# A change to a kernel

A Trainium2 kernel in raw Bass. Each change is traced through the code before it is run; then its result is given, and at the end why.

## The inputs

From the reference program:

~~~python
D_MODEL = 1024
BATCH = 1
SEQ = 512
DEPTH = 2
CHUNK = 64
HEAD_DIM = 64
MIX_WIDTH = D_MODEL
N_HEADS_TOTAL = MIX_WIDTH // HEAD_DIM
SWA_HEADS = N_HEADS_TOTAL // 2
SWA_KV_HEADS = SWA_HEADS // 4
FOX_HEADS = N_HEADS_TOTAL // 4
MLSTM_HEADS = N_HEADS_TOTAL - SWA_HEADS - FOX_HEADS
SWA_Q = SWA_HEADS * HEAD_DIM
SWA_KV = SWA_KV_HEADS * HEAD_DIM
FOX_W = FOX_HEADS * HEAD_DIM
MLSTM_W = MLSTM_HEADS * HEAD_DIM
IN_WIDTH = SWA_Q + 2 * SWA_KV + 3 * FOX_W + FOX_HEADS + 4 * MLSTM_W + 2 * MLSTM_HEADS
WINDOW = 128
WIN_CHUNKS = WINDOW // CHUNK
QBLK = 128
D_FF = 4 * D_MODEL
ROPE_THETA = 10000.0
EPS = 1e-6
SB_HEADS = 4
MLA_HEADS = 4
RWKV_HEADS = 8
SB_WIDTH = SB_HEADS * HEAD_DIM
MLA_WIDTH = MLA_HEADS * HEAD_DIM
RWKV_WIDTH = RWKV_HEADS * HEAD_DIM
MIX_WIDTH_2 = SB_WIDTH + MLA_WIDTH + RWKV_WIDTH
MLA_Q_LORA = 192
MLA_KV_LORA = 128
MLA_NOPE_DIM = 64
MLA_ROPE_DIM = 32
MLA_V_DIM = HEAD_DIM
RWKV_DECAY_LORA = 64
RWKV_AAA_LORA = 64
RWKV_GATE_LORA = 128
def setup_inputs(seed=0):
    out = dict(first_inputs(seed))
    for name, value in second_inputs(seed + 1).items():
        if name != "x":
            out[name + "_2"] = value
    return out
def setup_inputs(seed=0):
    import zlib
    import numpy as np
    out = dict(_drawn_inputs(seed))
    spreads = {}
    factors = {'norm1': 2.889,
     'swa_q_norm': 8.0,
     'swa_k_norm': 8.0,
     'swa_sinks': 8.0,
     'fox_q_norm': 8.0,
     'fox_k_norm': 8.0,
     'mlstm_i_bias': 64.0,
     'mlstm_out_norm': 6.944,
     'mla_q_norm_2': 8.0,
     'mla_kv_norm_2': 8.0,
     'rwkv_w2_2': 4.65,
     'rwkv_a0_2': 7.136,
     'rwkv_gn_g_2': 8.0,
     'rwkv_gn_b_2': 21.49,
     'ffn_conv_b_2': 8.0}
    for name, (base, spread) in spreads.items():
        noise = np.random.default_rng([zlib.crc32(name.encode()), seed]).standard_normal(out[name].shape)
        drawn = base * np.exp(spread * noise) if base else spread * noise
        out[name] = __import__('jax').numpy.asarray(drawn.astype(out[name].dtype))
    for name, factor in factors.items():
        out[name] = (out[name] * factor).astype(out[name].dtype)
    return out
~~~

## The kernel

This version passes the check below. Parts that the changes do not touch are left out, as marked.

~~~python
import numpy as np
import concourse.bass as bass
from concourse import mybir
from collections import namedtuple
from contextlib import ExitStack
NEG = -1.0e30
EPS = 1e-6
A_QK, A_G = 1664, 2572
ALPHA = 4 ** 0.25
CW = {}
def _lay(table, names):
    at = 0
# ... lines 13 to 88 left out
NPA = _lay(PA, [("qkg", 1152), ("sink", 8), ("gb", 12), ("on", 256)])
PB = {}
NPB = _lay(PB, [("w0", 512), ("gng", 512), ("gnb", 512), ("w2a2", 512), ("g2", 512), ("uq0", 384), ("uq1", 384),
                ("ukv", 512)])
PS = {}
NPS = _lay(PS, [("n1_0", 8), ("n1_1", 8), ("n2_0", 8), ("n2_1", 8)] + [
    (f"{n}_{l}", w) for l in (0, 1) for n, w in
# ... lines 96 to 119 left out
def split_plan():
# ... lines 121 to 128 left out
    for i in range(n_all):
# ... lines 130 to 133 left out
        elif i in (first_group(2) + 4, first_group(3) + 4):
            ring, turn = [0, 1], 0
        elif i in (first_group(2) + 12, first_group(3) + 12):
# ... lines 137 to 139 left out
        while len(slot) < min(i + n, allowed[i]):
# ... lines 141 to 205 left out
def turns(*strands):
    strands = list(strands)
    while strands:
# ... lines 209 to 215 left out
SINGLE = ("a_own cst idn psm ea ev fb fba fbv fence fe_c fe_d fe_e fe_g fe_k fe_p fe_r fe_t fg fra "
          "fv g_own gt gtr ha1 hd hh hi hl hp ht la lg ln ln_m ln_r lo lp lq lr lt lv ml_a ml_g ml_i "
          "ml_p ml_v ml_w ml_x mm n_rs n_sq n_ss n_t n_z nr out par po_a po_b po_g po_m po_z qa qt qv rs rw_a "
          "rw_l rw_q rw_t sc_k sc_p sc_y sq ss st_c st_d st_e st_l st_o st_s st_t st_x st_y st_z st_za "
          "t_rs t_sq t_ss uh ul v_own xadd ").split()
FOUR = ("at_e at_n at_o at_pa at_pv at_s at_t at_y pr_a pr_g pr_p pr_q pr_v x ").split()
TWO = ("raw ").split()
def program(nc, ap):
# ... lines 224 to 226 left out
    with ctx:
# ... lines 228 to 242 left out
        P = sb("P", max(NPA, NPB))
# ... lines 244 to 250 left out
        psum = ctx.enter_context(nc.psum_tensor("PS", [128, 4096], f32))
# ... lines 252 to 258 left out
        def C(n, a=0, b=None):
            o, w = CW[n]
            return CST[:, o + a:o + (w if b is None else b)]
# ... lines 262 to 265 left out
        def par(tab, t, n, a=0, b=None):
            o, w = tab[n]
            return t[:, o + a:o + (w if b is None else b)]
# ... lines 269 to 276 left out
        def bank(i, w=512):
            return psum[:, i * 512:i * 512 + w]
# ... lines 279 to 309 left out
        for name_, w_ in (("g0", 48), ("g1", 48), ("g2", 48), ("lfF", 16), ("ig", 16), ("lfM", 16), ("F", 16),
                          ("bb", 16), ("gt", 16), ("Gs", 32), ("AMs", 32), ("e", 16), ("mE", 16), ("cm", 16),
                          ("aT", 16), ("am", 16), ("wa", 16), ("M", 36), ("so", 32), ("sl", 32), ("wa8", 16),
# ... lines 313 to 340 left out
        def swa(n, p):
# ... lines 342 to 348 left out
            return Unit(4, 256, k0, 256, score, val,
                        YA[:, n, 256 * p:256 * p + 256].rearrange("p (h d) -> p h d", d=64),
                        par(PA, P, "sink", 4 * p, 4 * p + 4), None, None, n)
# ... lines 352 to 369 left out
        YB = SC[:, 8192:12288].rearrange("p (t c) -> p t c", t=4)
        SQ = R[:, 7168:9216].rearrange("p (c s) -> p c s", c=4)
        F_ = R[:, 0:7168].rearrange("p (c s) -> p c s", c=14)
# ... lines 373 to 399 left out
        def bufs(i, u):
            return buf_b(i) if u.fq is None and u.sink is None else buf_a(i)
        WD, GD = F_[:, 12, :], F_[:, 13, :]
# ... lines 403 to 411 left out
        ROOT, SQUARES, ROOT_ = SM[0:8, 64:576], KKv[0:8, 0, :], KKv[0:8, 1, :]
        wide01 = [LN[:, i * 512:(i + 1) * 512] for i in (0, 1, 4)] + [R[:, 10240:10752]] + \
                 [LN[:, i * 512:(i + 1) * 512] for i in (2, 3)] + \
                 [R[:, 7168 + i * 512:7680 + i * 512] for i in range(6)]
        wide23 = [R[:, 4096 + i * 512:4608 + i * 512] for i in range(5)] + \
                 [R[:, 10752 + i * 512:11264 + i * 512] for i in range(3)] + \
                 [SC[:, 4096 + i * 512:4608 + i * 512] for i in range(4)]
        rk = {}
        for j_, name_ in enumerate("XT XN T1 LT PT QT".split()):
# ... lines 421 to 429 stand in the diff
            return a.rearrange("p (g x) -> p g x", g=2)
        def g8(a):
            return a.rearrange("p (q s) -> p q s", q=8)
        def g24(a):
            return a.rearrange("p (g c s) -> p g c s", g=2, c=4)
        def of_tile(f, t):
            return f[:, :, t * 128:(t + 1) * 128].rearrange("p c (g s) -> p g c s", g=2)
        def m8(n):
            return mid(C(n), 8)
        def m24(n):
            return C(n).unsqueeze(1).unsqueeze(1).to_broadcast([128, 2, 4, 64])
        def pair_bank(b, o):
            p = psum[:, b * 512:b * 512 + 1024].rearrange("p (g c s) -> p g c s", g=2, c=8)
            return p[:, :, o // 64:o // 64 + 4, :]
        def pair_bank2(b, o):
            return psum[:, b * 512:b * 512 + 1024].rearrange("p (g x) -> p g x", g=2)[:, :, o:o + 256]
        def tensor(pe):
# ... lines 447 to 451 left out
            def mm(out, l_, r_, start=True, stop=True):
                return pe.matmul(out, l_, r_, start=start, stop=stop)
# ... lines 454 to 467 left out
            def transposed(src, ready):
                at["h2"] = n("h2", 8) - 8
                for t in range(4):
                    for c in range(8):
                        if t == 0:
                            bank_free(c)
                        if c == 0:
                            pe.wait_ge(*ready(t))
# ... lines 476 to 483 left out
            def chunk(key, ng, acts, form, banks, w=512, kt=(4, 4), freed=None):
                kbase, total = 0, sum(kt)
                for g in range(ng):
# ... lines 487 to 490 left out
                    for b in range(4):
# ... lines 492 to 511 left out
                        elif b == 3:
# ... lines 513 to 518 left out
            def by_tiles(key, acts, banks, kt, freed):
                i = at["group"]
                at["group"] += 2
                for b in range(4):
                    bank_free(banks[b])
                    sl = slice(b * 128, (b + 1) * 128)
                    for g in range(2):
# ... lines 526 to 537 left out
                        elif b == 3:
# ... lines 539 to 614 left out
            def attend(i, u):
                b0, b1 = 2 * i, 2 * i + 1
                ps = u.scores(i)
                if ("at", i) in n:
                    pe.wait_ge(s.at_y[i], n["at", i])
# ... lines 620 to 622 left out
                if u.sink is not None:
                    for h in (0, 2):
                        add_mask(ps[:, h:h + 2, :], mid(mask("swa", u.k0), 2), True)
                for h in (0, 2, 1, 3) if u.sink is not None else range(u.nh):
                    l_, r_ = u.score(h)
                    ins = pe.matmul(ps[:, h, :], l_, r_, start=u.sink is None, stop=u.sink is not None,
                                    skip_group_check=True)
                    if u.sink is None:
# ... lines 631 to 640 left out
                for g in range(0, len(blocks), 4):
                    b = (b0, b1)[(g // 4) % 2]
# ... lines 643 to 656 left out
                for h in range(u.nh):
                    for b in range(nb):
                        q = h * nb + b
                        ins = mm(bank(b0)[:, h * 64:(h + 1) * 64], PT[:, q * 128:(q + 1) * 128], u.val(h, b), b == 0,
                                 b == nb - 1)
                ins.then_inc(s.at_o[i], 1)
                yield
                yield
            def strand(i, units, lag=0):
                for _ in range(lag):
                    yield
                for u in units:
                    while u.fq is not None and "fox" not in flags:
# ... lines 670 to 676 stand in the diff
                pe.wait_ge(s.hd, 3 * l + 2)
                for t in range(4):
                    for u in range(t + 1):
                        ins = mm(bank(6)[:, t * 4:t * 4 + 4], C("U") if u == t else C("ones"),
                                 sm_at["lfF"][:, u * 4:u * 4 + 4], u == 0, u == t)
                ins.then_inc(s.hp, 1)
                n("hp")
                yield
                pe.wait_ge(s.hd, 3 * l + 3)
# ... lines 686 to 696 left out
                yield from mlstm(l)
# ... lines 698 to 833 left out
            def latent(l):
# ... lines 835 to 842 left out
                for t in range(4):
# ... lines 844 to 849 left out
                    mm(bank(b, 384), CQ[:, 0, ts_], par(PB, P, "uq0"), True, False)
                    mm(bank(b, 384), CQ[0:64, 1, ts_], par(PB, P, "uq1")[0:64, :], False, True).then_inc(s.lq, 1)
                    if t >= 2:
                        pe.wait_ge(s.lv, n("lv"))
                    mm(bank(6 + t % 2), CQ[:, 2, ts_], par(PB, P, "ukv")).then_inc(s.lp, 1)
# ... lines 855 to 876 left out
            def features(l):
                while "sb" not in flags:
                    yield
                pe.wait_ge(s.st_y, n["st_y"])
                for c in range(4):
                    mm(bank(c), par(PB, P, "w2a2")[64:128, c * 128:(c + 1) * 128],
# ... lines 883 to 889 left out
                for t in range(4):
                    pe.wait_ge(s.rw_a, 4 * l + t + 1)
                    mm(bank(t), WD[0:64, t * 128:(t + 1) * 128], par(PB, P, "w2a2")[0:64, :]).then_inc(s.fe_p, 1)
# ... lines 893 to 900 left out
                while "keys" not in flags:
# ... lines 902 to 913 left out
                while "mla" not in flags:
# ... lines 915 to 935 left out
                flags["feat"] = True
                yield
            def turned(c, src, b, sem):
                for t in range(4):
                    ins = tr(bank(b)[:, t * 128:(t + 1) * 128], src[:, c, t * 128:(t + 1) * 128])
                ins.then_inc(sem, 1)
            def by_chunk(b, lq, rq):
                for q in range(8):
                    for ch in range(2):
                        rr = slice(64 * ch, 64 * ch + 64)
# ... lines 946 to 952 stand in the diff
                def held(f):
                    return lambda q, rr: f[rr, q % 4, t * 128 + (q // 4) * 64:t * 128 + (q // 4) * 64 + 64]
                def tokens(f):
                    return lambda q, rr: f[rr, t * 512 + hq(q):t * 512 + hq(q) + 64]
                def pairs(o, lv, rv):
                    for c in range(4):
                        for g, ch in ((0, 0), (1, 1), (0, 1), (1, 0)):
                            rows, ts_ = slice(64 * g, 64 * g + 64), slice(t * 128 + 64 * ch, t * 128 + 64 * ch + 64)
                            ins = mm(bank(b0 + g)[64 * ch:64 * ch + 64, o + c * 64:o + (c + 1) * 64], lv[rows, c, ts_],
                                     rv[rows, c, ts_])
                    return ins
                def by_features(o, *operands):
                    for c in range(4):
                        for n_, (lq, rq) in enumerate(operands):
                            for g, ch in ((0, 0), (1, 1), (0, 1), (1, 0)):
                                rr, q = slice(64 * ch, 64 * ch + 64), 4 * g + c
                                ins = pe.matmul(bank(b0 + ch)[64 * g:64 * g + 64, o + c * 64:o + (c + 1) * 64],
                                                lq(q, rr), rq(q, rr), start=(n_ == 0), stop=(n_ == len(operands) - 1),
                                                skip_group_check=True)
                    return ins
                TM, MV = held(KKv), held(kF)
# ... lines 974 to 980 stand in the diff
                pe.wait_ge(s.pr_a[t], 11 * l + 1)
                pe.wait_ge(s.pr_v[t], 10 * l + 1)
                pairs(0, kF, KKv)
                pairs(256, AAv, rF).then_inc(s.pr_p[t], 1)
                yield
                pe.wait_ge(s.pr_v[t], 10 * l + 2)
                pairs(0, kF, rF).then_inc(s.pr_p[t], 1)
                yield
                pe.wait_ge(s.pr_v[t], 10 * l + 3)
                by_chunk(b1, cols(T1), tokens(VT)).then_inc(s.pr_q[t], 1)
                for lev in range(5):
# ... lines 992 to 994 left out
                    by_chunk(b0, TM, cols(XN)).then_inc(s.pr_q[t], 1)
                    yield
                    pe.wait_ge(s.pr_a[t], 11 * l + 3 + lev)
                    if lev < 4:
                        by_chunk(b1, cols(XT), cols(T1)).then_inc(s.pr_p[t], 1)
                    by_chunk(b0, cols(T1), cols(XT)).then_inc(s.pr_p[t], 1)
                    yield
                pe.wait_ge(s.pr_v[t], 10 * l + 8)
                by_chunk(b1, cols(XT), tokens(AT)).then_inc(s.pr_q[t], 1)
                by_chunk(b0, cols(XT), MV).then_inc(s.pr_q[t], 1)
                yield
                pe.wait_ge(s.pr_a[t], 11 * l + 9)
# ... lines 1007 to 1009 left out
                pe.wait_ge(s.pr_a[t], 11 * l + 10)
                by_features(0, (TM, cols(PT))).then_inc(s.pr_p[t], 1)
                yield
                pe.wait_ge(s.pr_v[t], 10 * l + 10)
                for q in range(8):
                    for n_, (lq, rq) in enumerate(((cols(PT), MV), (cols(QM_), tokens(VT)))):
                        for ch in range(2):
                            rr = slice(64 * ch, 64 * ch + 64)
                            ins = pe.matmul(bank(b0)[rr, hq(q):hq(q) + 64], lq(q, rr), rq(q, rr), start=(n_ == 0),
                                            stop=(n_ == 1), skip_group_check=True)
                ins.then_inc(s.pr_q[t], 1)
                flags["ready", t] = True
# ... lines 1022 to 1030 stand in the diff
                        if 0 < i < 7:
                            if i > 1:
                                pe.wait_ge(s.sc_k, 6 * l + i - 1)
                            Z0 = rk["XN"][(i - 1) // 2][:, 256 * ((i - 1) % 2):256 * ((i - 1) % 2) + 256]
                            M = rk["XT"][t][:, 256 * ch:256 * ch + 256]
# ... lines 1036 to 1042 stand in the diff
                    flags["states", t] = True
                    yield
# ... lines 1045 to 1055 stand in the diff
                        i = 2 * t + ch
                        if i:
                            gs = slice(64 * g, 64 * g + 64)
                            Z0 = rk["XN"][(i - 1) // 2][gs, 256 * ((i - 1) % 2) + c * 64:256 * ((i - 1) % 2) + c * 64 + 64]
                            ins = mm(bank(b + g)[64 * ch:64 * ch + 64, c * 64:(c + 1) * 64],
                                     rk["T1"][t][gs, 256 * ch + c * 64:256 * ch + (c + 1) * 64], Z0)
                ins.then_inc(s.sc_y, 1)
                yield
# ... lines 1064 to 1074 stand in the diff
                while ("states", 3) not in flags:
# ... lines 1076 to 1081 stand in the diff
                    yield
                    out_tile(b)
            def mixed(l):
                banks = [0, 1, 2, 3, 4, 5]
                for g in range(2):
                    i = at["group"]
                    at["group"] += 1
                    hi, lo = slot(i)
                    pe.wait_ge(s.lo, i + 1)
                    for k in range(4):
# ... lines 1092 to 1187 left out
        def vector(v):
# ... lines 1189 to 1195 left out
            def tt(out, a, b, o):
                return v.tensor_tensor(out, a, b, o)
            def ts(out, a, s1, s2, o0, o1):
                if o1 is None:
# ... lines 1200 to 1230 left out
            def chunk(ng, evict=None, tiles=False, late=False):
                while at["owed"]:
                    at["owed"] -= 1
                    low_parts()
                for g in range(ng):
                    if tiles and g == 1:
                        at["owed"] += 1
                    elif not late:
                        low_parts()
                    for b in range(4):
                        one_turn(beside)
                        if late and b == 1:
# ... lines 1243 to 1251 left out
            def first_split_b(l):
                while not flags.keys() >= {("post", 0), ("post", 1)}:
                    yield
                low_part(first_group(2 + l) + 12)
            def joint(l):
                while ("states", 3) not in flags:
# ... lines 1258 to 1295 left out
            def dense(key, beta=None, norm=None, scaled=False):
# ... lines 1297 to 1301 left out
                elif norm == "ln":
                    k = n("lns") - 1
                for h in range(2):
                    def add(b, h=h):
# ... lines 1306 to 1310 left out
                        elif beta is None:
# ... lines 1312 to 1330 left out
            def qk_norm(l):
                sm = SM[:, 1000:1216]
                for t in (0, 2, 1, 3):
# ... lines 1334 to 1352 left out
                    own(tt(zt, zt, par(PA, P, "qkg", 0, 1024), ALU.mult))
# ... lines 1354 to 1366 left out
            def qk_tail(l):
# ... lines 1368 to 1379 left out
                tt(z, z, mid(par(PA, P, "qkg", 1024, 1152), 4), ALU.mult)
            def attend(i, u):
                S_, PT, sm = bufs(i, u)
                S = u.probs(S_)
                mx, den, es, ms = (sm[:, 4 * j:4 * j + u.nh] for j in range(4))
                yield
                v.wait_ge(s.at_s[i], n(("at_s", i)))
                if u.fq is not None:
                    own(tt(S, u.scores(i), u.fb, ALU.subtract))
                    own(red(mx, S, ALU.max))
                else:
                    own(red(mx, u.scores(i), ALU.max))
                yield
                if u.sink is not None:
                    own(tt(mx, mx, u.sink, ALU.max))
                    tt(es, u.sink, mx, ALU.subtract)
                    ts(ms, mx, -1.0, None, ALU.mult, None).then_inc(s.at_n[i], 1)
                elif u.fq is not None:
                    own(tt(ms, mx, u.fq, ALU.add))
                    tt(ms, u.fq, ms, ALU.subtract).then_inc(s.at_n[i], 1)
                else:
                    ts(ms, mx, -1.0, None, ALU.mult, None).then_inc(s.at_n[i], 1)
                yield
                yield
                v.wait_ge(s.at_e[i], n(("at_e", i)))
                if u.sink is not None:
                    own(tt(den, den, es, ALU.add))
                v.reciprocal(den, den).then_inc(s.v_own, 1)
                inverse = n("own")
                count = u.nh * u.blocks()
                for g in range(0, count, 4):
                    k = n(("at_t", i))
                    m = min(4, count - g)
                    if (g // 4) % 2:
                        v.wait_ge(s.at_t[i], k)
                        v.tensor_copy(PT[:, g * 128:(g + m) * 128], bank(2 * i + 1, m * 128)).then_inc(s.at_pv[i], 1)
                yield
                yield
                v.wait_ge(s.at_o[i], n(("at_o", i)))
                v.wait_ge(s.v_own, inverse)
                tt(u.dst, u.out(i), last(den, 64), ALU.mult).then_inc(s.at_y[i], 1)
            def strand(i, units, lag=0):
                for _ in range(lag):
                    yield
                for u in units:
                    while u.fq is not None and "fox" not in flags:
# ... lines 1426 to 1432 stand in the diff
                g0, g1, g2, lfF, ig, lfM, F = (sm_at[x] for x in ("g0", "g1", "g2", "lfF", "ig", "lfM", "F"))
                v.wait_ge(s.par, 16 * (l + 1))
                tt(v3(g0, 4), Z[:, :, 2560:2572], mid(par(PA, P, "gb"), 4), ALU.add).then_inc(s.hd, 1)
                v.wait_ge(s.hd, 3 * l + 1)
                own(ts(g2, g0, 0.0, None, ALU.min, None))
                v.wait_ge(s.ha1, l + 1)
                own(tt(g2, g2, g1, ALU.subtract))
                v.tensor_copy(v3(lfF, 4), v3(g2, 4)[:, :, 0:4])
                v.tensor_copy(v3(ig, 4), v3(g0, 4)[:, :, 4:8])
                v.tensor_copy(v3(lfM, 4), v3(g2, 4)[:, :, 8:12]).then_inc(s.hd, 1)
# ... lines 1443 to 1449 left out
                yield from mlstm(l)
            def mlstm(l):
                (bb, gt, Gs, AMs, e_, ig, mE, cm, aT, am, wa, M, so, sl, wa8, so2, sl2, mp, inter, mt, wi, emt,
                 r_) = (sm_at[x] for x in ("bb", "gt", "Gs", "AMs", "e", "ig", "mE", "cm", "aT", "am", "wa", "M", "so",
# ... lines 1454 to 1485 left out
                v.memset(M[:, 0:4], 0.0)
                v.tensor_copy(Av[:, 0], v3(bank(6)[:, 0:16], 4))
                to_pe(v.tensor_copy(Av[:, 1], v3(bank(6)[:, 16:32], 4)))
                for i in range(8):
                    own(tt(M[:, 4 * i + 4:4 * i + 8], M[:, 4 * i:4 * i + 4], Gs[:, 4 * i:4 * i + 4], ALU.add))
                    own(tt(M[:, 4 * i + 4:4 * i + 8], M[:, 4 * i + 4:4 * i + 8], AMs[:, 4 * i:4 * i + 4], ALU.max))
                    if i % 3 == 2:
                        yield
                tt(sl, AMs, M[:, 4:36], ALU.subtract)
                own(tt(so, M[:, 0:32], Gs, ALU.add))
                tt(so, so, M[:, 4:36], ALU.subtract).then_inc(s.ml_x, 1)
# ... lines 1497 to 1505 left out
                for half in range(2):
                    rows = slice(64 * half, 64 * half + 64)
                    mv = M[rows, 0:32].rearrange("p (t c h) -> p t c h", t=4, c=2)[:, :, half, :]
# ... lines 1509 to 1534 left out
                for u in range(2):
# ... lines 1536 to 1576 left out
                    own(tt(v3(HCf, 2), v3(HCf, 2), mid(par(PA, P, "on"), 2), ALU.mult))
# ... lines 1578 to 1681 left out
            def features(l):
                while "sb" not in flags:
# ... lines 1684 to 1688 left out
                for t in range(4):
                    v.wait_ge(s.fe_p, 12 * l + t + 1)
                    tt(LW[:, t * 512:(t + 1) * 512], bank(t), par(PB, P, "w0"), ALU.add).then_inc(s.rw_l, 1)
# ... lines 1692 to 1697 left out
                while "keys" not in flags:
# ... lines 1699 to 1708 left out
                while "mla" not in flags:
# ... lines 1710 to 1724 left out
                    v.wait_ge(s.fe_g, 4 * l + (c or 4))
                    tt(kk8[:, :, 1:64], kk8[:, :, 1:64], e8[:, :, 0:63], ALU.mult).then_inc(s.fe_k, 1)
                yield
                for c in (1, 2, 3, 0):
                    v.wait_ge(s.fe_r, 9 * l + 5 + (c or 4))
                    v.tensor_copy(AT.rearrange("p (t c d) -> p c t d", t=4, c=4)[:, c],
                                  v3(bank(c), 4)).then_inc(s.fe_d, 1)
                yield
                flags["feat"] = True
# ... lines 1734 to 1740 stand in the diff
                v.wait_ge(s.pr_a[t], 11 * l + 1)
                tt(g24(XN), pair_bank(b0, 256), m24("L1"), ALU.mult).then_inc(s.pr_v[t], 1)
                v.wait_ge(s.pr_v[t], 10 * l + 1)
                yield
                tt(g8(XN), m8("I64"), g8(XN), ALU.subtract)
                v.wait_ge(s.pr_p[t], 14 * l + 2)
                tt(g24(T1), pair_bank(b0, 0), m24("SU"), ALU.mult)
                tt(g24(PT), pair_bank(b0, 256), m24("IU"), ALU.mult).then_inc(s.pr_v[t], 1)
                yield
                v.wait_ge(s.pr_p[t], 14 * l + 3)
                tt(g24(QM_), pair_bank(b0, 0), m24("IU"), ALU.mult).then_inc(s.pr_v[t], 1)
                for lev in range(5):
# ... lines 1753 to 1755 left out
                    if lev < 4:
                        v.wait_ge(s.pr_p[t], 14 * l + 4 + 2 * lev)
                        tt(XN, XN, bank(b1), ALU.subtract)
                    v.wait_ge(s.pr_p[t], 14 * l + (5 + 2 * lev if lev < 4 else 12))
                    tt(XT, XT, bank(b0), ALU.subtract).then_inc(s.pr_v[t], 1)
                    yield
                yield
                v.wait_ge(s.pr_p[t], 14 * l + 13)
                tt(g24(XT), pair_bank(b0, 0), m24("I64"), ALU.add).then_inc(s.pr_v[t], 1)
                yield
                v.wait_ge(s.pr_p[t], 14 * l + 14)
                tt(T1.rearrange("p (a c s) -> p a c s", a=2, c=4), pair_bank(b0, 0),
                   rF[:, :, t * 128:(t + 1) * 128].rearrange("p c (a s) -> p a c s", a=2), ALU.add).then_inc(s.pr_v[t], 1)
                yield
                flags["ready", t] = True
# ... lines 1771 to 1777 stand in the diff
                        i = 2 * t + ch
# ... lines 1779 to 1785 stand in the diff
            def post(l, t):
                while not flags.keys() >= gates_post(t):
                    yield
                mean, var, tmp, rs = (SM[:, 64 + 32 * t + 8 * j:72 + 32 * t + 8 * j] for j in range(4))
                yf = YB[:, t, 512:1024]
                yv = yf.rearrange("p (h d) -> p h d", h=8)
                yg = yf.rearrange("p (c g d) -> p g c d", c=4, g=2)
                rr = slice(64 if t == 0 else 0, 128)
                hg = rk["LT"][t].rearrange("p (c g d) -> p g c d", c=4, g=2)
                v.wait_ge(s.sc_y, 4 * l + t + 1)
# ... lines 1796 to 1802 stand in the diff
                tt(yv, yv, last(mean, 64), ALU.subtract).then_inc(s.po_m, 1)
                yield
                v.wait_ge(s.n_sq, 8 + 4 * l + t + 1)
                own(red(var, rk["XT"][t].rearrange("p (h d) -> p h d", h=8), ALU.add))
                ts(var, var, 1.0 / 64, 64e-5, ALU.mult, ALU.add).then_inc(s.n_ss, 1)
                yield
                v.wait_ge(s.n_rs, 8 + 4 * l + t + 1)
                own(newton(rs, var, tmp))
                own(tt(yv, yv, last(rs, 64), ALU.mult))
                own(tt(yf, yf, par(PB, P, "gng"), ALU.mult))
                yield
# ... lines 1814 to 1820 stand in the diff
            v.wait_ge(s.psm, 16)
            left = [rms_tile(0, t, 2 * t + 2) for t in range(4)]
            n("norms")
            n("sq", 8)
            for l in range(2):
                if l == 0:
                    low_part(0)
                transposed(lambda c: par(PS, PSM, f"n1_{l}", c, c + 1))
                gates(l)
                turns(*left)
# ... lines 1831 to 1838 left out
                for c in (0, 1, 2, 4, 3):
# ... lines 1840 to 1846 left out
                    elif c == 2:
                        beside.append(qk_tail(l))
                while beside:
# ... lines 1850 to 1872 left out
            for l in range(2):
# ... lines 1874 to 1888 left out
                for c in range(3):
                    if c == 0:
                        beside += [stick_, latent_norm(l)]
                    chunk(2, lambda b: shifted(4 * c + b, sets[1][b], UB[b], 13 + 4 * c + b), late=True)
# ... lines 1893 to 1923 left out
        def scalar(a):
# ... lines 1925 to 1928 left out
            def act(out, in_, f, bias=None, scale=1.0, acc=None):
                if acc is not None:
                    if bias is not None:
                        return a.activation(out, in_, f, scale=scale, bias=bias, accum_out=acc)
                    return a.activation(out, in_, f, scale=scale, accum_out=acc)
                if bias is not None:
# ... lines 1935 to 1948 left out
            def high_part(j):
                w = stream[j][1]
                a.wait_ge(s.raw[j % 2], 16 * (j // 2 + 1))
                if slot_prev[j] is not None:
# ... lines 1953 to 1964 left out
            def first_split(l):
                while ("at", 2) not in flags:
                    yield
                a.wait_ge(s.at_y[2], len(UNITS_A[2]) * (l + 1))
                high_part(first_group(l) + 11)
            def first_split_b(l):
                while not flags.keys() >= {("post", 0), ("post", 1)}:
                    yield
                a.wait_ge(s.po_z, 4 * l + 2)
                high_part(first_group(2 + l) + 12)
            def joint(l):
                while ("states", 3) not in flags:
# ... lines 1977 to 1980 left out
            def chunk(ng, evict=None, tiles=False, late=False):
                while at["owed"]:
                    at["owed"] -= 1
                    high_parts()
                for g in range(ng):
                    if tiles and g == 1:
                        at["owed"] += 1
                    elif not late:
                        high_parts()
                    for b in range(4):
                        one_turn(beside)
                        if late and b == 1:
# ... lines 1993 to 2023 left out
            def dense(norm=None):
# ... lines 2025 to 2028 left out
                elif norm == "ln":
# ... lines 2030 to 2044 left out
            def qk_norm(l):
                sm = SM[:, 1000:1216]
                for t in (0, 2, 1, 3):
# ... lines 2048 to 2052 left out
                    elif t == 1:
# ... lines 2054 to 2072 left out
            def attend(i, u):
                S_, PT, sm = bufs(i, u)
                S = u.probs(S_)
                mx, den, es, ms = (sm[:, 4 * j:4 * j + u.nh] for j in range(4))
                yield
                yield
                yield
                a.wait_ge(s.at_n[i], n(("at_n", i)))
                if u.sink is not None:
                    act(es, es, ACT.Exp)
                logits = u.scores(i) if u.fq is None else S
                for h in range(u.nh):
                    ins = act(S[:, h, :], logits[:, h, :], ACT.Exp, bias=ms[:, h:h + 1], acc=den[:, h:h + 1])
                ins.then_inc(s.at_e[i], 1)
                yield
                count = u.nh * u.blocks()
                for g in range(0, count, 4):
                    k = n(("at_t", i))
                    m = min(4, count - g)
                    if (g // 4) % 2 == 0:
                        a.wait_ge(s.at_t[i], k)
                        act(PT[:, g * 128:(g + m) * 128], bank(2 * i, m * 128), ACT.Copy).then_inc(s.at_pa[i], 1)
                yield
                yield
            def strand(i, units, lag=0):
                for _ in range(lag):
                    yield
                for u in units:
                    while u.fq is not None and "fox" not in flags:
# ... lines 2102 to 2108 stand in the diff
                g0, g1 = sm_at["g0"], sm_at["g1"]
                a.wait_ge(s.hd, 3 * l + 1)
                own(act(g1, g0, ACT.Abs))
                own(act(g1, g1, ACT.Exp, scale=-1.0))
                act(g1, g1, ACT.Ln, bias=C("eps", 3, 4)).then_inc(s.ha1, 1)
                yield
                yield
                for h in range(4):
                    a.wait_ge(s.hp, 5 * l + h + 2)
# ... lines 2118 to 2120 left out
                yield from mlstm(l)
            def mlstm(l):
                def ready():
# ... lines 2124 to 2129 left out
                ready()
# ... lines 2131 to 2133 left out
                ready()
# ... lines 2135 to 2138 left out
                ready()
# ... lines 2140 to 2146 left out
                for u in range(2):
# ... lines 2148 to 2161 left out
                    ready()
                    act(den.unsqueeze(2), NU[:, :, 64:65], ACT.Abs).then_inc(s.ml_a, 1)
                    ready()
                    act(S8f[:, 512:1024], S8f[:, 0:512], ACT.Square).then_inc(s.ml_a, 1)
                    yield
                    ready()
# ... lines 2168 to 2233 left out
            def features(l):
                while "sb" not in flags:
# ... lines 2236 to 2240 left out
                act(GD, GD, ACT.Sigmoid)
# ... lines 2242 to 2261 left out
                while "mla" not in flags:
                    yield
                turned(VT, 12 * l, (1, 2))
                yield
                turned(VT, 12 * l, (3, 0))
                yield
                turned(KT, 12 * l + 4)
                yield
                yield
                turned(BT, 12 * l + 8)
                flags["feat"] = True
# ... lines 2273 to 2279 stand in the diff
                while not flags.keys() >= gates_of(t):
                    yield
                a.wait_ge(s.pr_p[t], 14 * l + 1)
                act(g24(LT), pair_bank(b0, 0), ACT.Copy).then_inc(s.pr_a[t], 1)
                yield
                yield
                yield
                a.wait_ge(s.pr_q[t], 9 * l + 1)
                act(U, heads(b1), ACT.Copy).then_inc(s.pr_a[t], 1)
                for lev in range(5):
                    a.wait_ge(s.pr_q[t], 9 * l + 2 + lev)
                    act(T1, bank(b0), ACT.Copy).then_inc(s.pr_a[t], 1)
# ... lines 2292 to 2294 left out
                act(W, heads(b1), ACT.Copy, scale=-1.0).then_inc(s.pr_a[t], 1)
                a.wait_ge(s.pr_q[t], 9 * l + 8)
                act(U, heads(b0), ACT.Copy, scale=-1.0).then_inc(s.pr_a[t], 1)
                yield
                a.wait_ge(s.pr_v[t], 10 * l + 9)
                act(g2(XN), pair_bank2(b0, 256), ACT.Copy).then_inc(s.pr_a[t], 1)
                yield
                yield
                a.wait_ge(s.pr_q[t], 9 * l + 9)
                act(LT, bank(b0), ACT.Copy).then_inc(s.pr_a[t], 1)
                flags["ready", t] = True
# ... lines 2306 to 2312 stand in the diff
                            yield
                    flags["states", t] = True
                    yield
            def post(l, t):
                while not flags.keys() >= gates_post(t):
                    yield
                var, tmp, rs = (SM[:, 64 + 32 * t + 8 * j:72 + 32 * t + 8 * j] for j in (1, 2, 3))
                a.wait_ge(s.po_m, 4 * l + t + 1)
                act(rk["XT"][t], YB[:, t, 512:1024], ACT.Square).then_inc(s.n_sq, 1)
# ... lines 2322 to 2333 left out
            for l in range(2):
# ... lines 2335 to 2353 left out
                for c in (0, 1, 2, 4, 3):
                    chunk(2, scaled_z(c))
                    if c == 1 and l == 0:
                        a.wait_ge(s.cst, 32)
                        for m in mask_at:
                            act(mask(m), P[:, NPA + MW[m][0]:NPA + sum(MW[m])] if m in MW else C(m), ACT.Copy)
# ... lines 2360 to 2367 left out
                    elif c == 2:
                        beside.append(qk_tail(l))
                while beside:
# ... lines 2371 to 2393 left out
            for l in range(2):
# ... lines 2395 to 2414 left out
                for c in range(3):
# ... lines 2416 to 2418 left out
                    chunk(2, lambda b: mu_part(((2 + l, "r", c), b), 4 * c + b, sets[1][b], UB[b]), late=True)
# ... lines 2420 to 2452 left out
        def gpsimd(g):
# ... lines 2454 to 2458 left out
            def tt(out, a, b, o):
                return g.tensor_tensor(out, a, b, o)
            def ts(out, a, s1, s2, o0, o1):
                if o1 is None:
# ... lines 2463 to 2468 left out
            def qk_norm(l):
                sm = SM[:, 1000:1216]
                for t in (2, 3):
# ... lines 2472 to 2478 left out
                    own(tt(zt, zt, par(PA, P, "qkg", 0, 1024), ALU.mult))
# ... lines 2480 to 2501 left out
            def latent(l):
# ... lines 2503 to 2511 left out
                    tt(tq[2], x2, co, ALU.mult)
                    own(tt(tq[3], x1, si, ALU.mult))
                    tt(x1, tq[0], tq[1], ALU.subtract)
                    tt(x2, tq[2], tq[3], ALU.add).then_inc(s.lg, 1)
                yield from idle(7, "mla")
            def idle(k, flag):
                for _ in range(k):
                    yield
                flags[flag] = True
# ... lines 2521 to 2527 stand in the diff
                for _ in range(4):
                    yield
                flags["feat"] = True
                yield
            def prep(l, t):
                XT, T1, LT = (rk[x][t] for x in ("XT", "T1", "LT"))
                TM = of_tile(KKv, t)
                def decayed(m):
                    if t:
# ... lines 2537 to 2540 left out
                while not flags.keys() >= gates_of(t):
                    yield
                yield
                g.wait_ge(s.pr_a[t], 11 * l + 1)
# ... lines 2545 to 2555 left out
                    yield
                yield
                g.wait_ge(s.pr_v[t], 10 * l + 9)
                decayed(XT).then_inc(s.pr_g[t], 1)
                yield
                g.wait_ge(s.pr_v[t], 10 * l + 10)
                decayed(T1).then_inc(s.pr_g[t], 1)
                yield
                flags["ready", t] = True
# ... lines 2565 to 2571 stand in the diff
                            yield
                    flags["states", t] = True
                    yield
            def post(l, t):
                while not flags.keys() >= gates_post(t):
                    yield
                vt = VT[:, t * 512:(t + 1) * 512]
                v8 = vt.rearrange("p (h d) -> p h d", h=8)
                g.wait_ge(s.pr_q[t], 9 * l + 9)
                own(tt(v8, v8, last(BN[:, 8 * t:8 * t + 8], 64), ALU.mult))
                tt(vt, vt, par(PB, P, "gnb"), ALU.add).then_inc(s.po_b, 1)
# ... lines 2583 to 2593 left out
            for l in range(2):
                fence()
                flags.clear()
                turns(latent(l), idle(0, "sb"), strand(2), strand(3), features(l), *[prep(l, t) for t in range(4)],
                      scan(l), *[post(l, t) for t in range(4)])
                fence()
        def sync(sp):
# ... lines 2601 to 2606 left out
            for i, (src, w) in enumerate(stream):
                if i == 3:
                    sp.dma_start(CST[:, 128:NC_CONST], ap["cst"][:, 128:NC_CONST]).then_inc(s.cst, 16)
                    sp.dma_start(P[:, NPA:NPA + NC_MASKS], ap["msk"]).then_inc(s.cst, 16)
                if i == 4:
                    sp.dma_start(P[:, 0:NPA], ap["pA"][0]).then_inc(s.par, 16)
                for l in range(2):
                    if i == first_group(l) + 13:
                        whole(2 * l + 2)
                        if l == 0:
                            sp.dma_start(P[:, 0:NPA], ap["pA"][1]).then_inc(s.par, 16)
                        else:
                            sp.dma_start(P[:, 0:NPB], ap["pB"][0]).then_inc(s.par, 16)
                    if i == first_group(2 + l) + 16:
# ... lines 2621 to 2623 left out
                        if l == 0:
                            sp.dma_start(P[:, 0:NPB], ap["pB"][1]).then_inc(s.par, 16)
# ... lines 2626 to 2628 left out
                    if i == first_group(2 + l) + 12:
                        sp.wait_ge(s.at_y[2], 2 * len(UNITS_A[2]) + 4 * (l + 1))
                        sp.wait_ge(s.at_y[3], 4 * (l + 1))
# ... lines 2632 to 2640 left out
        def _(eng):
            sync(eng)
        @block.tensor
        def _(eng):
            tensor(eng)
        @block.vector
        def _(eng):
            vector(eng)
        @block.scalar
        def _(eng):
            scalar(eng)
        @block.gpsimd
        def _(eng):
# ... lines 2654 to 2658 left out
def arrays(i):
# ... lines 2660 to 2670 left out
    units = [0, 1, 4, 5, 2, 3, 6, 7]
    rows = np.concatenate([np.arange(h * 64, h * 64 + 64) for h in units] + [r(512, 1024)])
# ... lines 2673 to 2677 left out
    o["pA"] = np.stack([np.concatenate(
        [bc(i["swa_q_norm"][l])] * 8 + [bc(i["swa_k_norm"][l])] * 2 + [bc(i["fox_q_norm"][l])] * 4
        + [bc(i["fox_k_norm"][l])] * 4
        + [bc(i["swa_sinks"][l][units]), bc(i["fox_f_bias"][l]), bc(i["mlstm_i_bias"][l]), bc(i["mlstm_f_bias"][l]),
# ... lines 2682 to 2691 left out
    for l in range(2):
# ... lines 2693 to 2695 left out
        gs = []
        for h in range(2):
            for g in range(6):
# ... lines 2699 to 2701 left out
                gs.append(blk.transpose(1, 0, 2).reshape(128, 2048))
        dn.append(np.stack(gs))
# ... lines 2704 to 2745 left out
def kernel(**inputs):
    import concourse.bacc as _bacc
    from concourse import mybir as _mybir
    from concourse.bass_utils import run_bass_kernel_spmd as _run
# ... lines 2750 to 2754 left out
~~~

## The check

Each version is built for the chip and then run in the instruction-level simulator with its race detector on. The run must end, and the outputs must be finite and agree with the reference within bounds. A version can fail by a data race, a semaphore race, a deadlock, NaN or inf, wrong values, a read of memory that it has not written, or a refusal by the build. The simulator fills memory that was never written with NaN and refuses most reads of bytes that still belong to an earlier tile. The race detector takes semaphore waits and drains, with what follows from them, as order. Queue order serves between TensorE's matmuls and transposes, except in the row-tile case below; on another engine it does not order a compute instruction's write after an earlier compute instruction's read, whatever the distance. It also counts as data races, when nothing orders them, two engines on one PSUM bank and 32-partition quadrant, reads included; two matmuls from different row tiles of one tiling mode into one bank and quadrant; and two Pool instructions in which different Q7 cores both read or both write the same 16 partitions, the cores being counted from each operand's start partition. A wait on an engine's compute instruction covers its earlier compute instructions. Most reads of SBUF or PSUM bytes last written under another tensor's name are refused, padding included.

## Change 1, to the kernel above

~~~diff
--- before.py
+++ after.py
@@ -421,9 +421,17 @@
             rk[name_] = wide01[2 * j_:2 * j_ + 2] + wide23[2 * j_:2 * j_ + 2]
         DECAY = float(np.exp(-0.5))
         def gates_of(t):
-            return {"feat"} if t < 2 else {"feat", ("at", 2), ("at", 3)}
+            if t < 2:
+                return {"feat"}
+            return {"feat", ("late", 2), ("late", 3), ("ready", 0) if t == 2 else ("states", 1)}
         def gates_post(t):
             return {("states", t | 1), ("at", 2), ("at", 3)}
+        def prep_banks(t):
+            return 2 * (t % 2), 2 * (t % 2) + 1
+        def post_bank(t):
+            return 4 + 2 * (t % 2)
+        def scan_bank(i):
+            return 2 if i <= 3 else 0
         def hq(q):
             return (q % 4) * 128 + (q // 4) * 64
         def g2(a):
@@ -670,7 +678,10 @@
                         yield
                     while u.fq is None and u.sink is None and "mla" not in flags:
                         yield
-                    yield from attend(i, u)
+                    for _ in attend(i, u):
+                        yield
+                        if u is units[-1]:
+                            flags["late", i] = True
                 flags["at", i] = True
             def head(l):
                 yield
@@ -946,7 +957,7 @@
                         ins = mm(bank(b)[rr, q * 64:(q + 1) * 64], lq(q, rr), rq(q, rr))
                 return ins
             def prep(l, t):
-                b0, b1 = 2 * t, 2 * t + 1
+                b0, b1 = prep_banks(t)
                 XT, XN, T1, PT, QM_ = (rk[x][t] for x in ("XT", "XN", "T1", "PT", "QT"))
                 def cols(m):
                     return lambda q, rr: m[rr, q * 64:(q + 1) * 64]
@@ -974,7 +985,9 @@
                 while not flags.keys() >= gates_of(t):
                     yield
                 if t >= 2:
-                    pe.wait_ge(s.at_y[t], n["at", t])
+                    pe.wait_ge(s.pr_a[t - 2], 11 * l + 11)
+                if t == 3:
+                    pe.wait_ge(s.sc_k, 6 * l + 3)
                 pairs(0, AAv, KKv)
                 pairs(256, KKv, AAv).then_inc(s.pr_p[t], 1)
                 yield
@@ -1022,9 +1035,9 @@
                 yield
             def scan(l):
                 for t in range(4):
-                    while ("ready", t) not in flags:
+                    while ("ready", max(t, 1)) not in flags:
                         yield
-                    pe.wait_ge(s.pr_a[t], 11 * l + 11)
+                    pe.wait_ge(s.pr_a[max(t, 1)], 11 * l + 11)
                     pe.wait_ge(s.pr_g[t], 7 * l + 6)
                     for ch in range(2):
                         i = 2 * t + ch
@@ -1036,7 +1049,7 @@
                             for c in range(4):
                                 for g in range(2):
                                     gs = slice(64 * g, 64 * g + 64)
-                                    ins = mm(bank(0)[gs, c * 64:(c + 1) * 64], M[gs, c * 64:(c + 1) * 64],
+                                    ins = mm(bank(scan_bank(i))[gs, c * 64:(c + 1) * 64], M[gs, c * 64:(c + 1) * 64],
                                              Z0[gs, c * 64:(c + 1) * 64])
                             ins.then_inc(s.sc_p, 1)
                             yield
@@ -1045,11 +1058,12 @@
             def post(l, t):
                 while not flags.keys() >= gates_post(t):
                     yield
-                b = (2, 2, 4, 6)[t]
+                b = post_bank(t)
                 pe.wait_ge(s.pr_g[t], 7 * l + 7)
-                pe.wait_ge(s.pr_a[b // 2], 11 * l + 11)
-                if t == 1:
-                    pe.wait_ge(s.po_a, 4 * l + 1)
+                if t < 2:
+                    pe.wait_ge(s.at_y[2 + t], n["at", 2 + t])
+                else:
+                    pe.wait_ge(s.po_z, 4 * l + t - 1)
                 pe.wait_ge(s.sc_k, 6 * l + min(2 * t, 6))
                 for c in range(4):
                     for g, ch in ((0, 0), (1, 1), (0, 1), (1, 0)):
@@ -1064,11 +1078,8 @@
                 if t < 2:
                     yield
                     yield
-                if t == 1:
-                    pe.wait_ge(s.po_z, 4 * l + 1)
-                elif t:
-                    pe.wait_ge(s.po_a, 4 * l + t + 1)
-                mm(bank((1, 1, 4, 6)[t]), GD[:, t * 128:(t + 1) * 128], par(PB, P, "g2")).then_inc(s.po_g, 1)
+                pe.wait_ge(s.po_a, 4 * l + t + 1)
+                mm(bank(b), GD[:, t * 128:(t + 1) * 128], par(PB, P, "g2")).then_inc(s.po_g, 1)
                 yield
                 yield
             def joint(l):
@@ -1076,6 +1087,8 @@
                     yield
                 at["h2"] = n("h2", 8) - 8
                 pe.wait_ge(s.sc_k, 6 * l + 6)
+                pe.wait_ge(s.pr_a[2], 11 * l + 11)
+                pe.wait_ge(s.pr_a[3], 11 * l + 11)
                 pe.wait_ge(s.po_z, 4 * l + 2)
                 turned_y(lambda c, t: YB[:, t, c * 128:(c + 1) * 128], range(4), sets[0])
                 for b in range(3):
@@ -1426,7 +1439,10 @@
                         yield
                     while u.fq is None and u.sink is None and "mla" not in flags:
                         yield
-                    yield from attend(i, u)
+                    for _ in attend(i, u):
+                        yield
+                        if u is units[-1]:
+                            flags["late", i] = True
                     yield
                 flags["at", i] = True
             def head(l):
@@ -1734,7 +1750,7 @@
                 yield
             def prep(l, t):
                 XT, XN, T1, PT, QM_ = (rk[x][t] for x in ("XT", "XN", "T1", "PT", "QT"))
-                b0, b1 = 2 * t, 2 * t + 1
+                b0, b1 = prep_banks(t)
                 while not flags.keys() >= gates_of(t):
                     yield
                 yield
@@ -1771,7 +1787,7 @@
                 yield
             def scan(l):
                 for t in range(4):
-                    while ("ready", t) not in flags:
+                    while ("ready", max(t, 1)) not in flags:
                         yield
                     v.wait_ge(s.pr_a[t], 11 * l + 10)
                     for ch in range(2):
@@ -1779,7 +1795,7 @@
                         if 0 < i < 7:
                             Z1 = rk["XN"][t][:, 256 * ch:256 * ch + 256]
                             v.wait_ge(s.sc_p, 6 * l + i)
-                            tt(Z1, Z1, bank(0, 256), ALU.add).then_inc(s.sc_k, 1)
+                            tt(Z1, Z1, bank(scan_bank(i), 256), ALU.add).then_inc(s.sc_k, 1)
                             yield
                     flags["states", t] = True
                     yield
@@ -1796,7 +1812,7 @@
                 v.wait_ge(s.pr_a[t], 11 * l + 11)
                 if t == 0:
                     v.tensor_copy(yf[0:64], rk["LT"][t][0:64])
-                tt(yg[rr], hg[rr], pair_bank((2, 2, 4, 6)[t], 0)[rr], ALU.add).then_inc(s.po_a, 1)
+                tt(yg[rr], hg[rr], pair_bank(post_bank(t), 0)[rr], ALU.add).then_inc(s.po_a, 1)
                 v.wait_ge(s.po_a, 4 * l + t + 1)
                 own(red(mean, yv, ALU.add))
                 own(ts(mean, mean, 1.0 / 64, None, ALU.mult, None))
@@ -1814,7 +1830,7 @@
                 v.wait_ge(s.po_b, 4 * l + t + 1)
                 own(tt(yf, yf, VT[:, t * 512:(t + 1) * 512], ALU.add))
                 v.wait_ge(s.po_g, 4 * l + t + 1)
-                tt(yf, yf, bank((1, 1, 4, 6)[t]), ALU.mult).then_inc(s.po_z, 1)
+                tt(yf, yf, bank(post_bank(t)), ALU.mult).then_inc(s.po_z, 1)
                 yield
                 flags["post", t] = True
                 yield
@@ -2102,7 +2118,10 @@
                         yield
                     while u.fq is None and u.sink is None and "mla" not in flags:
                         yield
-                    yield from attend(i, u)
+                    for _ in attend(i, u):
+                        yield
+                        if u is units[-1]:
+                            flags["late", i] = True
                     yield
                 flags["at", i] = True
             def head(l):
@@ -2273,7 +2292,7 @@
                 yield
             def prep(l, t):
                 XN, T1, LT = (rk[x][t] for x in ("XN", "T1", "LT"))
-                b0, b1 = 2 * t, 2 * t + 1
+                b0, b1 = prep_banks(t)
                 W, U = of_tile(KKv, t), of_tile(kF, t)
                 def heads(b):
                     return bank(b).rearrange("p (g c s) -> p g c s", g=2, c=4)
@@ -2306,7 +2325,7 @@
                 yield
             def scan(l):
                 for t in range(4):
-                    while ("ready", t) not in flags:
+                    while ("ready", max(t, 1)) not in flags:
                         yield
                     for ch in range(2):
                         if 0 < 2 * t + ch < 7:
@@ -2521,7 +2540,8 @@
             def strand(i):
                 while "mla" not in flags:
                     yield
-                yield from idle(28, ("at", i))
+                yield from idle(22, ("late", i))
+                yield from idle(6, ("at", i))
             def features(l):
                 while "mla" not in flags:
                     yield
@@ -2565,7 +2585,7 @@
                 yield
             def scan(l):
                 for t in range(4):
-                    while ("ready", t) not in flags:
+                    while ("ready", max(t, 1)) not in flags:
                         yield
                     for ch in range(2):
                         if 0 < 2 * t + ch < 7:
~~~

### Trace

1. Inventory, in diff order.
- `gates_of`: preps 2 and 3 gate on `("late",2)`, `("late",3)`, plus `("ready",0)` or `("states",1)`. New helpers: `prep_banks` gives 0,1 / 2,3 / 0,1 / 2,3; `post_bank` gives 4, 6, 4, 6; `scan_bank` gives 2 for i ≤ 3, else 0.
- PE `strand`: sets `late` during the last unit.
- PE `prep`: new banks; the wait on `at_y[t]` becomes `pr_a[t-2]`, plus `sc_k` for t = 3.
- PE `scan`: gate and `pr_a` wait on max(t,1); output to `scan_bank(i)`.
- PE `post`: new bank, waits on `at_y[2+t]` or `po_z`; the gate matmul waits `po_a` and uses `bank(b)`.
- PE `joint`: two added `pr_a` waits.
- Vector, scalar and gpsimd: matching banks, gates and flags; gpsimd idles 22 then 6.

2. Do the `late` flags fall in the same turn on all engines? Vector `attend` shows six yields, and its strand adds one: 7 per unit. Four units (`4 * (l + 1)` on `at_y[2]`) make 28, which is the old `idle(28, ...)`. The flag is set after resuming from the last unit's first yield: 21 + 1 = 22. Scalar has 3 + 1 + 2 + 1 = 7, the same. Gpsimd has `idle(22, ("late", i))`, then 6 to `at`. PE's `attend` is partly left out; its strand has no extra yield, so seven inside would match. The counts agree where they are printed.

3. Bank reuse, prep 0 to prep 2 (banks 0,1). Could vector or scalar still read prep 0's banks? PE waits `s.pr_a[t - 2], 11 * l + 11`. Prep 0's scalar increments are LT 1, U 2, five T1 copies 3–7, W 8, U 9, XN 10, final LT 11. The eleventh reads `bank(b0)` after `pr_q` 9. PE issued that after `pe.wait_ge(s.pr_v[t], 10 * l + 10)`, vector's last read of those banks. Scalar's earlier reads are covered by the same engine's eleventh increment. Every reader is behind the wait.

4. Bank 2: prep 1, then scans, then prep 3. For t = 0 the scan writes i = 1 to bank 2 after `pr_a[1]` ≥ 11l+11, so prep 1 has been evacuated. i = 2 waits `sc_k` 6l+1, i = 3 waits 6l+2. Prep 3 waits `pr_a[1]` and `sc_k` 6l+3, the vector add that reads i = 3. The `("states",1)` gate places all three scans ahead of that wait in PE's list, so it can be met. The last trips i = 4, 5, 6 use bank 0 after `pr_a[2]` ≥ 11l+11, while prep 3 owns 2,3. Vector reads `bank(scan_bank(i), 256)`, the same function. No overlap.

5. Scan t = 0 no longer names `pr_a[0]`. Are XN[0] and XT[0] complete? XN[0] is scalar's tenth increment, and PE already passed `pe.wait_ge(s.pr_a[t], 11 * l + 10)` in prep 0. XT[0]'s gpsimd write is behind `pr_g[t]` 7l+6, kept. Ordered.

6. Post banks. Post 0 takes 4,5 and post 1 takes 6,7, which strands 2 and 3 used. The waits are `at_y[2]` and `at_y[3]` at `n["at", 2 + t]`; both `at` flags gate the post, so the counts are final, and `at_y` is the last PSUM read of a unit. Post 2 waits `po_z` 4l+1 and post 3 waits 4l+2; these are exactly the last reads by posts 0 and 1. Within a post, GD's matmul rewrites `bank(b)` only after `po_a` 4l+t+1, the vector read of the pair. The `bank(post_bank(t))` read waits `po_g`. In the paired matmuls, row half g goes to bank b+g, so different row tiles stay in different banks. Closed by those waits.

7. Deadlock from the new waits? With feat at turn F, preps 0 and 1 give `ready` near F+16. PE scans i = 1 at F+16, 2 at F+18, 3 at F+19, and states 1 comes at F+20; vector has the same yields. Prep 2 then begins when both `ready 0` and `late` stand; prep 3 follows states 1. Nothing in scans 0 or 1 needs prep 2 or 3, so the flag graph has no cycle. In post 0, vector does `po_a` in turn P; PE waits for it about three turns later. Vector's `po_g` wait is also about P+3, with PE's matmul depending only on turn P. Post 2 starts at states 3, more than a prep's length after prep 2 began at `late`, whereas posts 0 and 1 begin about six turns after `late`. So `po_g` of post 0 is already in PE's list before post 2 blocks on `po_z`. No cycle appears.

8. Joint. It reuses low banks: scans on bank 0 are closed by `sc_k` 6l+6, prep 2 and prep 3 by the two new `pr_a` waits. Posts 2 and 3 remain on 4 and 6 as before. The hidden `mixed` waits face unchanged owners.

9. SBUF overlap: prep 2 now starts during the last attention unit. Its tiles lie in `wide23`, which covers R 4096–6656, R 10752–12288 and SC 4096–6144. The R range up to 6656 is features 8–12 in `F_`. Does `buf_b(2)` or `buf_b(3)` cross these? Its definition is left out. PE's last-unit entry waits `at_y[i]` for the preceding unit before `late` is set, so everything older is closed in PE order. The last unit's own score and PT columns are open; no printed line shows them overlapping `wide23`.

10. Post's other operands. Scalar squares into `rk["XT"][t]`, formerly scan input M. It waits `po_m`, behind `sc_y`, which PE issues after scans of that pair. SM statistics start only under the unchanged `at` gates. XN[1] is still needed by scan 4 and post 2 while posts 0 and 1 finish; that relative order exists in the earlier version too, and the split's destination is not printed.

11. Weighing: bank handovers each have a wait on the last reader, flag turns match, and no wait cycle was found. The riskiest new access is prep 2's write to its `wide23` tiles beside the last unit, closed only up to the previous unit by PE's `at_y[i]` wait. For PSUM, the riskiest is prep 3 on bank 2, closed by `pe.wait_ge(s.sc_k, 6 * l + 3)`. A pass is expected, with a data race as the leading alternative.

Verdict before the run: it passes the check (chance of passing: 75 in 100).

### Result

The version passed the check. It also gave the right result on a Trainium2 chip.

## Why change 1 passed

A near version failed with a data race:

~~~text
PsumBankConflict: PSUM bank conflict (core 0): Activation READ(PS) and the earlier PE WRITE(PS) both use PSUM bank 2, partitions 0-31, and nothing orders them: the earlier instruction is PE instruction #7569 and engine Activation is only synchronized with PE instructions through #7562.
Prior Instruction I-9178 :  PE Matmult out=[dt.float32@PS_set+1216:[[4096, 64], [1, 64]]] in=[dt.float32@LN_set+2240:[[2560, 64], [1, 64]], dt.float32@LN_set+448:[[2560, 64], [1, 64]]] start_tensor_calc=True stop_tensor_calc=True tile_size=(64, 64) tile_position=(0, 0) 
[cut]
~~~

From that version to this one:

~~~diff
--- before.py
+++ after.py
@@ -1036,7 +1036,7 @@
             def scan(l):
                 for t in range(4):
-                    while ("ready", t) not in flags:
+                    while ("ready", max(t, 1)) not in flags:
                         yield
-                    pe.wait_ge(s.pr_a[t], 11 * l + 11)
+                    pe.wait_ge(s.pr_a[max(t, 1)], 11 * l + 11)
                     pe.wait_ge(s.pr_g[t], 7 * l + 6)
                     for ch in range(2):
@@ -1788,5 +1788,5 @@
             def scan(l):
                 for t in range(4):
-                    while ("ready", t) not in flags:
+                    while ("ready", max(t, 1)) not in flags:
                         yield
                     v.wait_ge(s.pr_a[t], 11 * l + 10)
@@ -2326,5 +2326,5 @@
             def scan(l):
                 for t in range(4):
-                    while ("ready", t) not in flags:
+                    while ("ready", max(t, 1)) not in flags:
                         yield
                     for ch in range(2):
@@ -2586,5 +2586,5 @@
             def scan(l):
                 for t in range(4):
-                    while ("ready", t) not in flags:
+                    while ("ready", max(t, 1)) not in flags:
                         yield
                     for ch in range(2):
~~~

The easiest break is the first scan product, i = 1. `scan_bank(i)` sends it to bank 2, which `prep_banks(1)` also gives to prep 1. In the near version the scan for t = 0 waited only on `s.pr_a[0]` and `s.pr_g[0]`, which say nothing about prep 1's last reader.

The message fits that product. The write at PS+1216 is 1024 + 192: bank 2, c = 3. Its inputs are LN+448, which is `rk["XT"][0]` at 256 + 192, and LN+2240, which is `rk["XN"][0]` at 192. With tile position (0, 0) that is i = 1, g = 0, the seventh of eight matmuls. #7569 is seven past #7562, the last PE instruction Activation was synchronized with. The reader is likely prep 1's `act(LT, bank(b0), ACT.Copy)`, since the message cuts off before naming it.

Here `pe.wait_ge(s.pr_a[max(t, 1)], 11 * l + 11)` holds the write until that eleventh scalar increment. PE's gate on `("ready", 1)` puts prep 1's last matmuls in PE's list before the wait, so it can be met. Vector's reads of prep 1's banks end at `pr_v[1]` 10l+10, which PE had already waited for.

The rule, two engines on one bank and quadrant with nothing ordering them, comes from the check and the message; the Trainium skill's PSUM page makes it a hardware collision.

The trace in hindsight. Step 4 decides it: scan i = 1 writes bank 2 only after `pr_a[1]` ≥ 11l+11, "so prep 1 has been evacuated". That is the line the near version lacked. The final weighing named prep 3's `sc_k` 6l+3 wait as the riskiest PSUM access instead; that wait is real, but the near version failed at the scan's first product, i = 1.

Step 2 rested on PE's partly hidden `attend`, step 7 on turn counts through hidden lines, step 8 on `mixed`, and step 9 on the unseen `buf_b`. The pass shows that no race or deadlock arose at these places in the simulator, and the chip run separately gave right results.

To carry over. When PSUM banks are reassigned so that a later stage writes a bank of a different tile's stage, check that the writer waits for the last readers of that bank's current owner, not only for the tile whose data it consumes.
